# A change to a kernel

A Trainium2 kernel in Tile for eight cores. Each change is traced through the code before it is run; then its result is given, and at the end why.

## The inputs

From the reference program:

~~~python
D_MODEL = 1024
BATCH = 1
SEQ = 512
DEPTH = 2
CONV_WIDTH = 3
A_WIDTH = D_MODEL // 2
A_HEADS = 8
B_WIDTH = D_MODEL // 2
POOL_WINDOWS = (2, 4, 8, 16)
N_POOL_GROUPS = len(POOL_WINDOWS)
POOL_GROUP = B_WIDTH // N_POOL_GROUPS
EVEN_IN = 3 * A_WIDTH + B_WIDTH
HEAD_DIM = 64
N_HEADS = D_MODEL // HEAD_DIM
DILATED_PAIRS = ((128, 1), (512, 4), (2048, 16))
N_REL_BUCKETS = 32
REL_MAX_DISTANCE = 2048
D_FF = 2816
EPS = 1e-6
MASK_VALUE = -1e30
N_EVEN = (DEPTH + 1) // 2
N_ODD = DEPTH // 2
kernel_name = "hybrid_conv_pool_dilated_attn_trunk"
_drawn_inputs = setup_float32
def setup_float32(seed: int = 0) -> dict:
    key = jax.random.key(0)
    ks = jax.random.split(key, 20)
    f32 = jnp.float32
    def nrm(k, shape, scale):
        return jax.random.normal(k, shape, f32) * scale
    return {
        "x": nrm(ks[0], (BATCH, SEQ, D_MODEL), 1.0),
        "rel_bias": nrm(ks[1], (N_REL_BUCKETS, N_HEADS), 0.5),
        "even_norm": 1.0 + nrm(ks[2], (N_EVEN, D_MODEL), 0.02),
        "even_w_in": nrm(ks[3], (N_EVEN, D_MODEL, EVEN_IN), D_MODEL ** -0.5),
        "even_conv_w": nrm(ks[4], (N_EVEN, CONV_WIDTH, A_WIDTH), CONV_WIDTH ** -0.5),
        "even_pool_w": nrm(ks[5], (N_EVEN, N_POOL_GROUPS, POOL_GROUP, POOL_GROUP), POOL_GROUP ** -0.5),
        "even_pool_scale": 1.0 + nrm(ks[6], (N_EVEN, B_WIDTH), 0.02),
        "even_w_out": nrm(ks[7], (N_EVEN, D_MODEL, D_MODEL), D_MODEL ** -0.5),
        "odd_norm": 1.0 + nrm(ks[8], (N_ODD, D_MODEL), 0.02),
        "odd_w_qkv": nrm(ks[9], (N_ODD, D_MODEL, 3 * D_MODEL), D_MODEL ** -0.5),
        "odd_q_norm": 1.0 + nrm(ks[10], (N_ODD, HEAD_DIM), 0.02),
        "odd_k_norm": 1.0 + nrm(ks[11], (N_ODD, HEAD_DIM), 0.02),
        "odd_w_o": nrm(ks[12], (N_ODD, D_MODEL, D_MODEL), D_MODEL ** -0.5),
        "ffn_norm": 1.0 + nrm(ks[13], (DEPTH, D_MODEL), 0.02),
        "ffn_w_up": nrm(ks[14], (DEPTH, D_MODEL, 2 * D_FF), D_MODEL ** -0.5),
        "ffn_conv_w": nrm(ks[15], (DEPTH, CONV_WIDTH, 2 * D_FF), CONV_WIDTH ** -0.5),
        "ffn_conv_b": nrm(ks[16], (DEPTH, 2 * D_FF), 0.02),
        "ffn_w_down": nrm(ks[17], (DEPTH, D_FF, D_MODEL), D_FF ** -0.5),
    }
def setup_float32(seed=0):
    import zlib
    import numpy as np
    out = dict(_drawn_inputs(seed))
    spreads = {}
    factors = {'even_pool_scale': 5.192,
     'odd_norm': 8.0,
     'odd_q_norm': 8.0,
     'odd_k_norm': 8.0,
     'ffn_norm': 3.309,
     'ffn_conv_b': 3.44}
    for name, (base, spread) in spreads.items():
        noise = np.random.default_rng([zlib.crc32(name.encode()), seed]).standard_normal(out[name].shape)
        drawn = base * np.exp(spread * noise) if base else spread * noise
        out[name] = __import__('jax').numpy.asarray(drawn.astype(out[name].dtype))
    for name, factor in factors.items():
        out[name] = (out[name] * factor).astype(out[name].dtype)
    return out
def setup_inputs():
    return {k: jnp.asarray(v).astype(jnp.bfloat16) for k, v in setup_float32(0).items()}
~~~

## The kernel

This version passes the check below. Parts that the changes do not touch are left out, as marked.

~~~python
import math
from contextlib import ExitStack
import numpy as np
from concourse import mybir
import concourse.bass as bass
from concourse.masks import make_identity
G8 = [list(range(8))]
BF = mybir.dt.bfloat16
F16 = mybir.dt.float16
F32 = mybir.dt.float32
ACTF = mybir.ActivationFunctionType
ALU = mybir.AluOpType
S = 512
NC = 4
T = 128
EPS = 1e-6
ALL = ("core_a", "core_b", "hbm")
def input_shard_spec():
# ... lines 19 to 24 stand in the diff
        "ffn_w_down": (None, ALL, None),
        "even_conv_w": (None, None, ALL),
    }
def _bucket(d):
    d = np.asarray(d)
    f = np.maximum(d, 1).astype(np.float32)
    large = 16 + (np.log(f / np.float32(16)) / np.float32(math.log(2048 / 16)) * np.float32(16)).astype(np.int32)
    large = np.minimum(large, 31)
    return np.where(d < 16, d, large)
def _rel_consts():
    e = np.arange(640)
    d = 511 - e
    mult = ((d >= 0) & (d <= 128)).astype(np.float64) + ((d >= 0) & (d % 4 == 0)) + ((d >= 0) & (d % 16 == 0))
    ok = (d >= 0) & (mult > 0)
    add = np.where(ok, np.log(np.maximum(mult, 1.0)), -1e30).astype(np.float32)
# ... lines 40 to 51 left out
        band = ((j - i >= 0) & (j - i < k)).astype(np.float32)
        t[c, :, 0:128] = band / np.minimum(j + 1, k) - (i == j)
        t[c, :, 128:256] = band / k - (i == j)
        t[c, :, 256:384] = (j + 128 - i < k) / np.float32(k)
    return t
class Bank:
    def __init__(self):
        self.uses = 0
        self.phys = None
class Op:
# ... lines 62 to 77 stand in the diff
        o.alts, o.dur, o.eng, o.dma, o.lat = [(eng, dur, fn), *alt], dur, eng, dma, lat
        o.idx, o.succs, o.banks, o.done = len(self.ops), [], [], None
        preds = set()
        for k in r:
            if k in self.lastw:
                preds.add(self.lastw[k])
        for k in w:
            if k in self.lastw:
                preds.add(self.lastw[k])
            preds.update(self.reads.get(k, ()))
        for k in r:
            self.reads.setdefault(k, []).append(o.idx)
        for k in w:
            self.lastw[k] = o.idx
            self.reads[k] = []
        for b in {k for k in (*r, *w) if isinstance(k, Bank)}:
            b.uses += 1
            o.banks.append(b)
        preds.discard(o.idx)
        o.preds = preds
        for p in preds:
            self.ops[p].succs.append(o.idx)
        self.ops.append(o)
    def run(self):
# ... lines 102 to 111 left out
        free = {e: 0.0 for e in self.LAT}
        dma_free = 0.0
        table = None
        banks = [[0.0, i] for i in range(len(self.physical))]
        while ready:
            best = None
            for o in ready:
                need = sum(b.phys is None for b in o.banks)
                if need > len(banks):
                    continue
                t0 = sorted(banks)[need - 1][0] if need else 0.0
                pick = None
                for a in o.alts:
                    e = a[0]
                    t = max(t0, free[e])
                    for p in o.preds:
                        q = ops[p]
                        t = max(t, q.done - (self.LAT[e] - self.SELF[e] if q.eng == e and not q.dma else 0.0))
# ... lines 130 to 136 stand in the diff
                key = (round(pick[0] / 0.06), -o.prio - (self.BOOST if o.banks and not need else 0.0), o.idx)
                if best is None or key < best[0]:
                    best = (key, pick[0], o, pick[1])
            _, t, o, (eng, dur, fn) = best
            ready.remove(o)
            for b in o.banks:
                if b.phys is None:
# ... lines 144 to 150 stand in the diff
            free[eng] = t + dur
            end = t + dur
            if o.dma:
                dma_free = max(dma_free, end + (0.4 if eng == "P" else 0.55)) + o.dma
                end = dma_free
            o.done = end + o.lat + self.LAT[eng]
            for b in o.banks:
                b.uses -= 1
                if b.uses == 0:
                    banks.append([o.done, b.phys])
            fn()
# ... lines 162 to 165 left out
        assert all(o.done is not None for o in ops)
# ... lines 167 to 175 left out
        plan = Planner(banks[:7])
        _record(nc, tc, ins, outs, cp, dp, stack, plan, banks[7])
def _record(nc, tc, ins, outs, cp, dp, stack, plan, spare):
    V, A, P, PE, SP = nc.vector, nc.scalar, nc.gpsimd, nc.tensor, nc.sync
    eng_obj = {"V": V, "A": A, "P": P, "SP": SP}
    out = outs[0]
    ins = {k: v.ap() if hasattr(v, "ap") and callable(getattr(v, "ap")) else v[tuple(slice(None) for _ in v.shape)] for k, v in ins.items()}
    x = ins["x"][0]
    pid = SP.partition_id()
# ... lines 185 to 189 left out
    def ps(b):
        return plan.physical[b.phys]
    def load(dst, src, w, kb, r=(), eng="SP"):
        plan(eng, 0.5, lambda: eng_obj[eng].dma_start(out=dst(), in_=src()), r=r, w=[w], dma=kb / 345.0, lat=0.8)
    def mm(n, fn, r, w, cnt=1):
        plan("PE", cnt * 0.067 * max(n, 64) / 128, fn, r=r, w=w)
    def evac(n, dst, src, r, w, scaled=None):
        kw = {} if scaled is None else {"scale": scaled}
        fa = lambda: A.activation(dst, src(), ACTF.Copy, **kw)
        if scaled is None:
            fv = lambda: V.tensor_copy(out=dst, in_=src())
        else:
            fv = lambda: V.tensor_scalar(out=dst, in0=src(), scalar1=scaled, scalar2=None, op0=ALU.mult)
        plan("A", 0.055 + n / 1200 + (0.11 if scaled is not None else 0.0), fa, r, w,
             alt=[("V", 0.07 + n / 960 + (0.06 if scaled is not None else 0.0), fv)])
    def tt(n, out_, in0, in1, op, r, w):
        plan("V", 0.07 + n / 1920, lambda: V.tensor_tensor(out=out_(), in0=in0(), in1=in1(), op=op), r, w,
# ... lines 207 to 226 stand in the diff
    wo = T_([128, 1024], BF, "wo")
    oh = T_([32, 640], F16, "oh")
    addt = T_([2, 640], F32, "addt")
    rb = T_([32, 2], BF, "rb")
    idb = T_([128, 128], BF, "idb")
    idh = T_([128, 128], F16, "idh")
    ones = T_([128, 128], F16, "ones")
    onesb = T_([128, 1], BF, "onesb")
# ... lines 235 to 241 stand in the diff
    fw = [T_([128, 24], F32, f"fw{l}") for l in range(2)]
    fexp = [T_([128, 2, 6, 128], F16, f"fexp{l}") for l in range(2)]
    xres = T_([128, S], F32, "xres")
    jf = T_([128, 128], F32, "jf")
    ttab = [T_([128, 512], F32, f"ttab{h}") for h in range(2)]
    ra = [[T_([128, 8, T], F16, f"ra{s}_{c}") for c in range(NC)] for s in range(4)]
    xgs = [[T_([128, 8, T], F16, f"xg{s}_{c}") for c in range(NC)] for s in range(3)]
    stss = [[T_([128, 8, 1], F32, f"sts{s}_{c}") for c in range(NC)] for s in range(3)]
    ogs = [T_([128, 8, T], BF, f"og{c}") for c in range(NC)]
    tdr = dp.tile([2, 640], F32, name="tdr")
    def col(i):
        return pc[:, i:i + 1]
    _tmp = {}
    def tmp(shape, dt, name, i, n=2):
        k = (name, i % n)
# ... lines 257 to 263 stand in the diff
        sem = sems.pop()
        def go():
            inc = cc.remote_dma_broadcast_einops(dst, src, remote_sem=sem, rearrange="R p S f -> S p R f")
            cc.wait_inc(sem, inc, acquire=[dst])
        plan("P", 0.1, go, r=r, w=[w], dma=0.73, lat=0.22)
    def all_gather(dst, src, r, w, d=0.73):
        sem = sems.pop()
        def go():
# ... lines 272 to 297 stand in the diff
    row(rows[10:11, :], ins["odd_norm"], 4, "P")
    for i, nm in ((11, "odd_q_norm"), (12, "odd_k_norm")):
        g = ins[nm]
# ... lines 301 to 314 stand in the diff
             ("crow", l), 8, r=["crow"])
    load(lambda: crow[12:16, 0:352],
         lambda: ins["ffn_conv_b"].rearrange("l (h c f) -> l h c f", h=2, c=8)[:, :, bass.ds(pid, 1), :].rearrange("l h c f -> l h (c f)"),
         ("crow", 2), 8, r=["crow"])
    for l in range(2):
        plan("P", 0.4, lambda l=l: P.memset(wu[l][:, :, :, 352:384], 0.0), w=[("wupad", l)])
    def load_ffn(l):
        sv = ins["ffn_w_up"][l].rearrange("(k p) (h c f) -> p k h c f", p=128, h=2, c=8)
        for h in range(2):
            for kk in range(4):
                dst = wu[l][:, kk * 2:kk * 2 + 2, h, 0:352]
                sl = sv[:, kk * 2:kk * 2 + 2, h]
                yield dst, (lambda sl=sl: sl[:, :, bass.ds(pid, 1), :].rearrange("p k c f -> p k (c f)")), ("wu", l, h, kk), 180
# ... lines 328 to 339 stand in the diff
            for kk in range(2):
                gated(wqkv[:, kk * 4:kk * 4 + 4, j, :], lambda j=j, kk=kk: qv[:, kk * 4:kk * 4 + 4, j, bass.ds(pid, 1), :].rearrange("p k c f -> p k (c f)"),
                      ("wqkv", j, kk), 256, after=("vb", 0, 0, 0))
        gated(wo[:], lambda: ins["odd_w_o"][0], "wo", 256, after=("vb", 0, 0, 0))
    b = Bank()
# ... lines 345 to 357 stand in the diff
    for hf in range(2):
        b = Bank()
        mm(512, lambda b=b, hf=hf: PE.matmul(ps(b)[64:128, :], pwt[:], wog[:, hf * 512:hf * 512 + 512], start=True, stop=True), ["pwt", "wog"], [b])
        evac(512, wm[64:128, hf * 512:hf * 512 + 512], lambda b=b: ps(b)[64:128, :], [b], [("wmb", hf)])
    b = Bank()
    for t in range(3):
        mm(16, lambda b=b, t=t: PE.matmul(ps(b)[:, t * 16:t * 16 + 16], crow[:, t * 128:t * 128 + 128], idb[:16, :16], start=True, stop=True),
           ["crow", "idb", ("crow", 0), ("crow", 1), ("crow", 2)], [b])
    for l in range(2):
        for h in range(2):
            def fwc(b=b, l=l, h=h):
                wv = fw[l][:, h * 12:h * 12 + 12].rearrange("p (t w) -> p t w", w=4)
                cvv = ps(b)[:, 0:48].rearrange("p (t r) -> p t r", r=16)
                V.tensor_scalar(out=wv[:, :, 0:3], in0=cvv[:, :, l * 6 + h:l * 6 + h + 5:2], scalar1=1.0, scalar2=None, op0=ALU.mult)
                V.tensor_scalar(out=wv[:, :, 3:4], in0=cvv[:, :, 12 + l * 2 + h:13 + l * 2 + h], scalar1=1.0, scalar2=None, op0=ALU.mult)
            plan("V", 0.15, fwc, [b], [("fw", l, h)])
        for tap in range(2):
            for h in range(2):
                io = lambda l=l, tap=tap, h=h: (fexp[l][:, tap, h * 3:h * 3 + 3], fw[l][:].rearrange("p (t w) -> p t w", w=4)[:, h * 3:h * 3 + 3, tap].unsqueeze(2).to_broadcast([128, 3, 128]))
                plan("P", 0.42, lambda io=io: P.tensor_copy(out=io()[0], in_=io()[1]), [("fw", l, h)], [("fexp", l, tap, h)],
                     alt=[("A", 0.41, lambda io=io: A.activation(io()[0], io()[1], ACTF.Copy))])
    b = Bank()
# ... lines 380 to 386 stand in the diff
        load(lambda: addt[:], lambda: add_d[:], "addt", 5)
        load(lambda: rb[:], lambda: ins["rel_bias"].rearrange("b (c h) -> b c h", h=2)[:, bass.ds(pid, 1), :].rearrange("b c h -> b (c h)"), "rb", 4)
        load(lambda: jf[:], lambda: flip_d[:], "jf", 64)
        for lo, hi in ((0, 512), (512, 640)):
            b = Bank()
            mm((hi - lo), lambda b=b, lo=lo, hi=hi: PE.matmul(ps(b)[0:2, 0:hi - lo], rb[:], oh[:, lo:hi], start=True, stop=True), ["rb", "oh"], [b])
            plan("V", 0.6, lambda b=b, lo=lo, hi=hi: V.tensor_tensor(out=addt[:, lo:hi], in0=ps(b)[0:2, 0:hi - lo], in1=addt[:, lo:hi], op=ALU.add), [b], ["addt"])
        load(lambda: tdr[:], lambda: addt[:], "tdr", 5, r=["addt"])
        for h in range(2):
            tr_, kt = tmp([128, 512], F32, "sn", h)
# ... lines 397 to 404 stand in the diff
            evac(512, part[:, hf * 4:hf * 4 + 4, :], lambda hf=hf: ps(halves[hf])[:].rearrange("p (m t) -> p m t", m=4), [halves[hf]], [(kp, hf)])
        r_ = ra[s][c]
# ... lines 407 to 419 stand in the diff
            def total():
                for k in range(8):
                    PE.matmul(ps(bs)[:, 0:T], idh[:], r_[:, k, :], start=(k == 0), stop=(k == 7))
            mm(128, total, [("ra", s, c), "idh"], [bs], cnt=8)
            plan("V", 0.2, lambda: V.tensor_tensor(out=xr, in0=xr, in1=ps(bs)[:, 0:T], op=ALU.add), [bs], [kx])
        pay, kpay = tmp([128, T], F16, f"pay", c)
        plan("V", 0.2, lambda: V.tensor_scalar(out=pay[:], in0=xr, scalar1=col(gcol), scalar2=None, op0=ALU.mult), [kx, "pc"], [kpay],
             alt=[("A", 0.3, lambda: A.activation(pay[:], xr, ACTF.Copy, scale=col(gcol)))])
        xg = xgs[s][c]
        kg = ("xg", s, c)
        all_gather(xg[:], pay[:], kpay, kg)
        sq, ks = tmp([128, T], BF, "sq", c)
        plan("A", 0.2, lambda: A.activation(sq[:], xr, ACTF.Square), [kx], [ks])
        b = Bank()
        mm(1, lambda: PE.matmul(ps(b)[:, 0:1], sq[:], onesb[:], start=True, stop=True), [ks, "onesb"], [b])
        st, kst = tmp([128, 1], F32, "st", c)
        plan("V", 0.07, lambda: V.tensor_scalar(out=st[:], in0=ps(b)[:, 0:1], scalar1=EPS / 8, scalar2=None, op0=ALU.add), [b], [kst])
# ... lines 437 to 441 left out
        plan("P", 0.5, lambda: P.tensor_tensor(out=rstd[:], in0=ms[:], in1=nhalf[:, 0:1], op=ALU.pow), [kms, "nhalf"], [kr])
        if not need_bc:
            ex, kex = tmp([128, 1], F32, "ex", c, 4)
            plan("V", 0.07, lambda: V.tensor_scalar(out=ex[:], in0=ms[:], scalar1=EPS, scalar2=None, op0=ALU.mult), [kms], [kex])
        if not need_bc:
            return (xg, kg), (ex, kex), (rstd, kr)
        dg, kd = tmp([128, 128], F16, "dg", c)
        plan("V", 0.16, lambda: V.tensor_scalar(out=dg[:], in0=idh[:], scalar1=rstd[:], scalar2=None, op0=ALU.mult), [kr, "idh"], [kd])
        b2 = Bank()
        mm(128, lambda: PE.matmul(ps(b2)[:, 0:T], ones[:], dg[:], start=True, stop=True), [kd, "ones"], [b2])
        rbc, kb = tmp([128, T], F16, f"rbc{s}", c, 4)
        evac(128, rbc[:], lambda: ps(b2)[:, 0:T], [b2], [kb])
        return (xg, kg), (rbc, kb)
    def last(c, xr, kx, r_, kp):
        b = Bank()
        mm(512, lambda: PE.matmul(ps(b)[:, 0:T], xr, idf[:], start=True, stop=False), [kx, "idf", (kp, 0), (kp, 1)], [b])
        def total():
# ... lines 459 to 464 stand in the diff
        all_gather(og[:], ft[:], kt, ("og", c))
        load(lambda: out[0, c * T:(c + 1) * T, :], lambda: og[:].rearrange("p r f -> p (r f)"), ("out", c), 256, r=[("og", c)])
    def project(ws, rk):
        halves = []
        for hf in range(2):
            d = Bank()
            def go(d=d, hf=hf):
                for m in range(4):
                    f0 = (hf * 4 + m) * 128
                    for i, (w, r) in enumerate(ws):
                        PE.matmul(ps(d)[:, m * T:(m + 1) * T], w[:, f0:f0 + 128], r, start=(i == 0), stop=(i == len(ws) - 1))
            mm(128, go, rk, [d], cnt=4 * len(ws))
            halves.append(d)
        return halves
    zb = T_([64, 2 + S], F16, "zb")
    plan("V", 0.06, lambda: V.memset(zb[:, 0:2], 0.0), w=[("zb", -1)])
    Y = T_([128, S], F16, "Y")
    pt = T_([128, NC, 64], F16, "pt")
# ... lines 483 to 526 stand in the diff
            if c:
                PE.matmul(ps(po)[64:128, 0:T], pt[:, c - 1, :], wt[:, 256:384], start=True, stop=False)
            PE.matmul(ps(po)[64:128, 0:T], pt[:, c, :], wt[:, 128:256] if c else wt[:, 0:128], start=(c == 0), stop=True)
        mm(128, pool, [("pt", c), ("pt", c - 1), "wt"], [po], cnt=2)
        evac(128, Y[64:128, t0:t0 + T], lambda: ps(po)[64:128, 0:T], [po], [("Yb", c)])
        hs, kh = tmp([64, T], F16, "hs", c)
        evac(128, hs[:], lambda: ps(pj)[0:64, 0:T], [pj], [kh])
        plan("V", 0.2, lambda: V.tensor_tensor(out=zb[:, 2 + t0:2 + t0 + T], in0=ps(pj)[64:128, 0:T], in1=hs[:], op=ALU.mult), [pj, kh], [("zb", c)])
        y, ky = tmp([64, T], F16, "y", c)
        plan("V", 0.16, lambda: V.tensor_scalar(out=y[:], in0=zb[:, 2 + t0:2 + t0 + T], scalar1=pc[0:64, 15:16], scalar2=None, op0=ALU.mult), [("zb", c), "pc"], [ky])
        plan("V", 0.26, lambda: V.scalar_tensor_tensor(out=y[:], in0=zb[:, 1 + t0:1 + t0 + T], scalar=pc[0:64, 14:15], in1=y[:], op0=ALU.mult, op1=ALU.add), [("zb", c), ("zb", c - 1), "pc"], [ky])
        plan("V", 0.26, lambda: V.scalar_tensor_tensor(out=y[:], in0=zb[:, t0:t0 + T], scalar=pc[0:64, 13:14], in1=y[:], op0=ALU.mult, op1=ALU.add), [("zb", c), ("zb", c - 1), "pc"], [ky])
        plan("V", 0.2, lambda: V.tensor_tensor(out=Y[0:64, t0:t0 + T], in0=ps(pj)[0:64, T:2 * T], in1=y[:], op=ALU.mult), [pj, ky], [("Ya", c)])
        halves = project([(wm[:], Y[:, t0:t0 + T])], [("Ya", c), ("Yb", c), "wma", ("wmb", 0), ("wmb", 1)])
        nxt.append(finish(0, c, halves, 8, True))
    def ffn_chunk(l, s, c, cur, gcol, need_bc):
        t0 = c * T
        (xg, kg), (rbc, kb) = cur
        vb = lambda: big[f"vb{l}"]
        if c == 0:
# ... lines 547 to 553 stand in the diff
        for h in range(2):
            b = Bank()
            hs = slice(h * 3, h * 3 + 3)
            for m in range(3):
                def go(b=b, h=h, m=m):
# ... lines 559 to 566 stand in the diff
            for m in range(h * 3, h * 3 + 3):
                plan("A", 0.387, lambda m=m: A.activation(acc[:, m, :], vb()[:, m, 2 + t0:2 + t0 + T], ACTF.Identity, scale=fw[l][:, m * 4 + 2:m * 4 + 3], bias=fw[l][:, m * 4 + 3:m * 4 + 4]),
                     [("vb", l, h, c), ("fw", l, h)], [(ka, m)],
                     alt=[("V", 0.17, lambda m=m: V.tensor_scalar(out=acc[:, m, :], in0=vb()[:, m, 2 + t0:2 + t0 + T], scalar1=fw[l][:, m * 4 + 2:m * 4 + 3], scalar2=fw[l][:, m * 4 + 3:m * 4 + 4], op0=ALU.mult, op1=ALU.add))])
            am = [(ka, m) for m in range(h * 3, h * 3 + 3)]
            tt(384, lambda hs=hs: t1[:, hs, :], lambda hs=hs: vb()[:, hs, 1 + t0:1 + t0 + T], lambda hs=hs: fexp[l][:, 1, hs], ALU.mult, [*rv, ("fexp", l, 1, h)], [(k1, h)])
            tt(384, lambda hs=hs: t1[:, hs, :], lambda hs=hs: t1[:, hs, :], lambda hs=hs: t2[:, hs, :], ALU.add, [(k2, h)], [(k1, h)])
            tt(384, lambda hs=hs: acc[:, hs, :], lambda hs=hs: acc[:, hs, :], lambda hs=hs: t1[:, hs, :], ALU.add, [(k1, h)], am)
        th, kt = tmp([128, 3, T], F16, "th", c)
        g_, u_ = [(ka, m) for m in range(3)], [(ka, m) for m in range(3, 6)]
        plan("A", 0.45, lambda: A.activation(th[:], acc[:, 0:3, :], ACTF.Silu), g_, [kt], table="silu")
        hb, kh = tmp([128, 3, T], F16, "hb", c)
        tt(384, lambda: hb[:], lambda: th[:], lambda: acc[:, 3:6, :], ALU.mult, [kt, *u_], [kh])
        halves = project([(wd[l][0:kp, kt_, :], hb[0:kp, kt_, :]) for kt_, kp in ((0, 128), (1, 128), (2, 96))], [kh, *(("wd", l, t) for t in range(3))])
        return finish(s, c, halves, gcol, need_bc)
    kT = T_([128, S], F16, "kT")
    vt = T_([128, NC, 128], F16, "vt")
    def attention(c, cur):
        t0 = c * T
# ... lines 586 to 588 left out
        for k4 in range(2):
            def go(k4=k4):
                for k in range(k4 * 4, k4 * 4 + 4):
                    PE.matmul(ps(qp)[:, 0:384], xg[:, k, :], wqkv[:, k].rearrange("p j f -> p (j f)"), start=(k == 0), stop=(k == 7))
            mm(384, go, [kg, *(("wqkv", j, k4) for j in range(3))], [qp], cnt=4)
        sq, ksq = tmp([128, 256], F32, "sqq", c)
        plan("A", 0.3, lambda: A.activation(sq[:], ps(qp)[:, 0:256], ACTF.Square), [qp], [ksq])
        s4, k4_ = tmp([128, 4], F32, "sum4", c)
        plan("V", 0.33, lambda: V.reduce_sum(out=s4[:], in_=sq[:].rearrange("p (a b) -> p a b", a=4), axis=mybir.AxisListType.X), [ksq], [k4_])
        plan("V", 0.13, lambda: V.tensor_scalar(out=s4[:], in0=s4[:], scalar1=1.0 / 64, scalar2=ex[:], op0=ALU.mult, op1=ALU.add), [kex], [k4_])
        r4, kr4 = tmp([128, 4], F32, "r4", c)
        plan("P", 1.0, lambda: P.tensor_tensor(out=r4[:], in0=s4[:], in1=nhalf[:], op=ALU.pow), [k4_, "nhalf"], [kr4])
        qk, kqk = tmp([128, 4, 64], F16, "qk", c)
        plan("V", 0.35, lambda: V.tensor_tensor(out=qk[:], in0=ps(qp)[:, 0:256].rearrange("p (a b) -> p a b", a=4), in1=r4[:].unsqueeze(2).to_broadcast([128, 4, 64]), op=ALU.mult), [qp, kr4], [kqk])
        evac(128, vt[:, c, :], lambda: ps(qp)[:, 256:384], [qp, kr], [("vt", c)], scaled=rstd[:])
        tp_ = Bank()
        for j in range(2):
            mm(128, lambda j=j: PE.matmul(ps(tp_)[:, j * T:(j + 1) * T], qk[:, 2 * j:2 * j + 2, :].rearrange("p a b -> p (a b)"), idh[:], start=True, stop=True), [kqk, "idh"], [tp_])
        qT, kqT = tmp([128, T], F16, "qT", c)
        evac(128, qT[:], lambda: ps(tp_)[:, 0:T], [tp_], [kqT])
        evac(128, kT[:, t0:t0 + T], lambda: ps(tp_)[:, T:2 * T], [tp_, "gqk"], [("kT", c)], scaled=gqk[:])
        op_ = Bank()
        for h in range(2):
            hp = slice(h * 64, h * 64 + 64)
            sp_ = Bank()
            mm(n, lambda hp=hp, sp_=sp_: PE.matmul(ps(sp_)[:, 0:n], qT[hp, :], kT[hp, 0:n], start=True, stop=True), [kqT, *(("kT", j) for j in range(c + 1))], [sp_])
# ... lines 615 to 621 stand in the diff
            rd, krd = tmp([128, 1], F32, "rd", h)
            plan("V", 0.08, lambda rd=rd, den=den: V.reciprocal(out=rd[:], in_=den[:]), [kden], [krd])
            dg, kdg = tmp([128, 128], F16, "dga", h)
            plan("V", 0.16, lambda dg=dg, rd=rd: V.tensor_scalar(out=dg[:], in0=idh[:], scalar1=rd[:], scalar2=None, op0=ALU.mult), [krd, "idh"], [kdg])
            tb = Bank()
            def tps(tb=tb, p_=p_, dg=dg):
                for j in range(c + 1):
                    PE.matmul(ps(tb)[:, j * T:(j + 1) * T], p_[:, j * T:(j + 1) * T], dg[:], start=True, stop=True)
            mm(128, tps, [kp_, kdg], [tb], cnt=c + 1)
            pT, kpT = tmp([128, 512], F16, "pT", h)
            evac(n, pT[:, 0:n], lambda tb=tb: ps(tb)[:, 0:n], [tb], [kpT])
            def pv(hp=hp, pT=pT):
                for j in range(c + 1):
                    PE.matmul(ps(op_)[hp, 0:T], vt[:, j, hp], pT[:, j * T:(j + 1) * T], start=(j == 0), stop=(j == c))
            mm(128, pv, [kpT, *(("vt", j) for j in range(c + 1))], [op_], cnt=c + 1)
        oT, koT = tmp([128, T], F16, "oT", c)
# ... lines 638 to 647 stand in the diff
        plan.chunk, plan.stage = c, 1
        cur.append(ffn_chunk(0, 1, c, nxt[c], 10, False))
    plan.chunk = None
    load_attention()
    nxt = cur
    cur = []
    for c in range(NC):
        plan.chunk, plan.stage = c, 2
        cur.append(attention(c, nxt[c]))
    plan.chunk = None
    for item in load_ffn(1):
        gated(*item, after=("vt", 0))
    for c in range(NC):
# ... lines 661 to 664 stand in the diff
~~~

## The check

Each version is built for the chip and then run in the instruction-level simulator with its race detector on. The run must end, and the outputs must be finite and agree with the reference within bounds. A version can fail by a data race, a semaphore race, a deadlock, NaN or inf, wrong values, a read of memory that it has not written, or a refusal by the build. The simulator fills memory that was never written with NaN and refuses most reads of bytes that still belong to an earlier tile. Tile gives a tile its slot at its first write; tiles of one tag take their slots in the order in which the code first writes them, while other ready work may be reordered; a deadlock over slots is found when the kernel is built.

## Change 1, to the kernel above

~~~diff
--- before.py
+++ after.py
@@ -19,6 +19,7 @@
     return {
         "even_pool_w": (None, ("core_a", "core_b"), "hbm", None),
         "even_pool_scale": (None, ("core_a", "core_b")),
+        "even_norm": (None, ALL),
         "odd_norm": (None, ALL),
         "odd_w_o": (None, ALL, None),
         "ffn_norm": (None, ALL),
@@ -62,16 +63,15 @@
     __slots__ = ("gate", "chunk", "stage", "table", "alts", "dur", "eng", "preds", "succs", "banks", "dma", "lat", "prio", "path", "done", "left", "idx")
 class Planner:
     LAT = {"PE": 0.2, "V": 0.13, "A": 0.15, "P": 0.08, "SP": 0.1}
-    SKEW = (0.0, 0.0, 0.0, 2.0)
-    GATE = 0.3
+    SKEW = (0.0, 0.0, 0.0, 0.0)
     LOAD = 1.3
-    BIAS = {}
+    BIAS = {'P': 0.2, 'V': 0.15}
     BOOST = 0.0
     SELF = {"PE": 0.0, "V": 0.13, "A": 0.13, "P": 0.05, "SP": 0.0}
     def __init__(self, banks):
         self.chunk, self.stage = None, 0
         self.ops, self.lastw, self.reads, self.physical, self.filler = [], {}, {}, banks, None
-    def __call__(self, eng, dur, fn, r=(), w=(), dma=0.0, lat=0.0, alt=(), gate=False, table=None):
+    def __call__(self, eng, dur, fn, r=(), w=(), dma=0.0, lat=0.0, alt=(), gate=None, table=None):
         o = Op()
         o.table = table
         o.gate, o.chunk, o.stage = gate, self.chunk, self.stage
@@ -130,7 +130,7 @@
                     if e == "A" and o.table not in (None, table):
                         t = max(t, free[e] + self.LOAD)
                     if o.gate:
-                        t = max(t, dma_free - self.GATE)
+                        t = max(t, dma_free - o.gate)
                     f = t + a[1] + self.BIAS.get(e, 0.0)
                     if pick is None or f < pick[2]:
                         pick = (t, a, f)
@@ -144,7 +144,9 @@
                     banks.sort()
                     b.phys = banks.pop(0)[1]
             if eng == "PE":
-                for _ in range(int((t - max(free[eng], 0.6)) * 0.6 / (0.43 if t < 7.0 else 0.27))):
+                idle = t - max(free[eng], 2.6)
+                dur += 0.06 if idle > 0.05 else 0.0
+                for _ in range(int(idle * 0.9 / 0.213) if t < 6.5 else int(idle * 0.8 / 0.133)):
                     self.filler()
             o.eng = eng
             table = o.table if eng == "A" and o.table else table
@@ -207,20 +209,21 @@
              alt=[("P", 0.1 + n / 490, lambda: P.tensor_tensor(out=out_(), in0=in0(), in1=in1(), op=op))])
     def T_(shape, dt, name):
         return cp.tile(shape, dt, name=name)
-    xt = [T_([128, 1024], BF, f"xt{c}") for c in range(NC)]
+    xns = [T_([128, 8, T], F16, f"xn{c}") for c in range(NC)]
+    sts0 = [T_([128, 8, 1], F32, f"msts_{c}") for c in range(NC)]
     big = {}
-    big["wi_raw"] = cp.tile([128, 8, 4, 64], BF, name="wi_raw", tag="vb")
+    big["wi_raw"] = T_([128, 8, 4, 64], BF, "wi_raw")
     rows = T_([32, 128], BF, "rows")
-    rown = T_([8, 128], BF, "rown")
+    rown = T_([1, 128], BF, "rown")
     crow = T_([16, 384], BF, "crow")
     xo = T_([128, NC, 128], BF, "xo")
     pw = T_([64, 128], BF, "pw")
     wog = T_([128, 1024], BF, "wog")
     woa = T_([64, 1024], BF, "woa")
     wt = T_([128, 384], F16, "wt")
-    warm = T_([128, 512], BF, "warm")
+    warm = T_([128, 256], BF, "warm")
     idf = T_([128, 128], F32, "idf")
-    pcb = T_([128, 8], BF, "pcb")
+    gown = T_([128, 1], F32, "gown")
     wu = [T_([128, 8, 2, 384], BF, f"wu{l}") for l in range(2)]
     wd = [T_([128, 3, 1024], BF, f"wd{l}") for l in range(2)]
     wqkv = T_([128, 8, 3, 128], BF, "wqkv")
@@ -235,7 +238,6 @@
     nhalf = T_([128, 4], F32, "nhalf")
     dmy = T_([128, 1], F32, "dmy")
     pc = T_([128, 32], F32, "pc")
-    wi = T_([128, 8, 256], F16, "wi")
     gqk = T_([128, 1], F32, "gqk")
     wm = T_([128, 1024], F16, "wm")
     pwt = T_([128, 64], F16, "pwt")
@@ -257,7 +259,7 @@
         if k not in _tmp:
             _tmp[k] = T_(shape, dt, f"{name}_{i % n}")
         return _tmp[k], k
-    every = [t[:] for grp in (*ra, *xgs, *stss, ogs) for t in grp]
+    every = [t[:] for grp in (*ra, *xgs, *stss, ogs, xns, sts0) for t in grp]
     cc = stack.enter_context(tc.collective(replica_groups=G8, shared_outs=every, sems=len(every)))
     sems = list(cc.sems)
     def all_to_all(dst, src, r, w):
@@ -272,26 +274,25 @@
             inc = cc.remote_dma_broadcast_einops(dst, src, remote_sem=sem, repeat="R p f -> S p R f")
             cc.wait_inc(sem, inc, acquire=[dst])
         plan("P", 0.1, go, r=[r], w=[w], dma=d, lat=0.22)
-    plan("V", 0.3, lambda: V.memset(warm[:], 1.0), w=["warm"])
     plan("V", 0.1, lambda: V.memset(rows[:], 0.0), w=["rows"])
     plan("V", 0.06, lambda: V.memset(nhalf[:], -0.5), w=["nhalf"])
     plan("A", 1.4, lambda: A.activation(dmy[:], nhalf[:, 0:1], ACTF.Silu), r=["nhalf"], w=["dmy"], table="silu")
-    plan.filler = lambda: PE.matmul(spare[:], warm[:, 0:128], warm[:], start=True, stop=True)
-    plan("PE", 0.43, plan.filler, r=["warm"], w=["spare"])
+    plan.filler = lambda: PE.matmul(spare[:, 0:256], warm[:, 0:128], warm[:], start=True, stop=True)
     plan("V", 0.21, lambda: V.memset(crow[:], 0.0), w=["crow"])
     plan("P", 1.0, lambda: make_identity(nc, idb[:]), w=["idb"])
     plan("V", 0.1, lambda: V.tensor_copy(out=idh[:], in_=idb[:]), r=["idb"], w=["idh"])
     plan("V", 0.1, lambda: V.memset(ones[:], 1.0), w=["ones"])
     plan("V", 0.06, lambda: V.memset(onesb[:], 1.0 / 1024), w=["onesb"])
     plan("V", 0.2, lambda: V.tensor_copy(out=idf[:], in_=idb[:]), r=["idb"], w=["idf"])
-    load(lambda: xt[0][:], lambda: x[0:128, :], ("xt", 0), 256)
+    for c in range(NC):
+        load(lambda c=c: xo[:, c, :], lambda c=c: x[c * T:(c + 1) * T, :].rearrange("p (r f) -> p r f", f=128)[:, bass.ds(pid, 1), :].rearrange("p r f -> p (r f)"), ("xo", c), 64)
     wi_v = ins["even_w_in"][0].rearrange("(k p) (j c f) -> p k j c f", p=128, j=4, c=8)
     for dst, j in ((0, 0), (1, 2), (2, 1), (3, 3)):
         load(lambda dst=dst: big["wi_raw"][:, :, dst, :],
              lambda j=j: wi_v[:, :, j, bass.ds(pid, 1), :].rearrange("p k c f -> p k (c f)"), ("wi_raw", dst), 256)
     def row(dst, src, i, eng):
         load(lambda: dst, lambda: src, ("row", i), 4, r=["rows"], eng=eng)
-    row(rown[:], ins["even_norm"][0].rearrange("(k f) -> k f", f=128), 0, "A")
+    row(rown[:], ins["even_norm"], 0, "A")
     row(rows[13:16, 0:64], ins["even_conv_w"][0], 1, "A")
     row(rows[16:17, :], ins["even_pool_scale"], 2, "A")
     row(rows[8:10, :], ins["ffn_norm"], 3, "P")
@@ -301,14 +302,11 @@
         row(rows[i:i + 1, :].rearrange("o (h f) -> o h f", h=2), bass.AP(g.tensor, g.offset, [[1, 1], [0, 2], [1, 64]]), i - 6, "P")
     nrow = 7
     rowkeys = [("row", i) for i in range(1, nrow)]
-    for c in range(1, NC):
-        load(lambda c=c: xt[c][:], lambda c=c: x[c * T:(c + 1) * T, :], ("xt", c), 256)
     load(lambda: pw[:], lambda: ins["even_pool_w"][0, 0], "pw", 16)
     w_out = ins["even_w_out"][0]
     load(lambda: wog[:], lambda: w_out[bass.ds((pid // 2) * 128 + 512, 128), :], "wog", 256)
     load(lambda: woa[:], lambda: w_out[bass.ds(pid * 64, 64), :], "woa", 128)
     load(lambda: wt[:], lambda: pool_d[bass.ds(pid, 1)].rearrange("a p f -> (a p) f"), "wt", 96)
-    load(lambda: xo[:], lambda: x.rearrange("(c p) (r f) -> p c r f", p=128, f=128)[:, :, bass.ds(pid, 1), :].rearrange("p c r f -> p c (r f)"), "xo", 256)
     for l in range(2):
         load(lambda l=l: crow[l * 6:l * 6 + 6, 0:352],
              lambda l=l: ins["ffn_conv_w"][l].rearrange("w (h c f) -> w h c f", h=2, c=8)[:, :, bass.ds(pid, 1), :].rearrange("w h c f -> w h (c f)"),
@@ -328,12 +326,16 @@
         for t in range(2):
             yield wd[l][:, t, :], (lambda t=t: ins["ffn_w_down"][l, t * 128:t * 128 + 128]), ("wd", l, t), 256
         yield wd[l][0:96, 2, :], (lambda: ins["ffn_w_down"][l, 256:352]), ("wd", l, 2), 192
-    def gated(dst, sf, key, kb, after=None):
+    def gated(dst, sf, key, kb, after=None, gate=0.8):
         edge = dst[:, 0, 0:1] if len(dst.shape) == 3 else dst[:, 0:1]
-        plan("P", 0.08, lambda: P.memset(edge, 0.0), r=[after] if after else [], w=[key], gate=True)
+        plan("P", 0.08, lambda: P.memset(edge, 0.0), r=[after] if after else [], w=[key], gate=gate)
         load(lambda: dst, sf, key, kb)
-    for item in load_ffn(0):
-        gated(*item)
+    def load_up():
+        for item in list(load_ffn(0))[:8]:
+            gated(*item, gate=1.6)
+    def load_down():
+        for item in list(load_ffn(0))[8:]:
+            gated(*item, after=("Ya", 1), gate=0.6)
     qv = ins["odd_w_qkv"][0].rearrange("(k p) (j c f) -> p k j c f", p=128, j=3, c=8)
     def load_attention():
         for j in range(3):
@@ -345,13 +347,10 @@
     mm(32, lambda b=b: PE.matmul(ps(b)[:, 0:32], rows[:], idb[:32, :32], start=True, stop=True), ["rows", "idb", *rowkeys], [b])
     plan("V", 0.12, lambda b=b: V.tensor_copy(out=pc[:], in_=ps(b)[:, 0:32]), [b], ["pc"])
     b = Bank()
-    mm(8, lambda b=b: PE.matmul(ps(b)[:, 0:8], rown[:], idb[:8, :8], start=True, stop=True), ["idb", ("row", 0)], [b])
-    plan("V", 0.1, lambda b=b: V.tensor_copy(out=pcb[:], in_=ps(b)[:, 0:8]), [b], ["pcb"])
-    for j in range(4):
-        plan("V", 0.6, lambda j=j: V.tensor_tensor(out=wi[:, :, j * 64:j * 64 + 64], in0=big["wi_raw"][:, :, j, :], in1=pcb[:].unsqueeze(2).to_broadcast([128, 8, 64]), op=ALU.mult),
-             ["pcb", ("wi_raw", j)], [("wi", j)], alt=[("P", 1.1, lambda j=j: P.tensor_tensor(out=wi[:, :, j * 64:j * 64 + 64], in0=big["wi_raw"][:, :, j, :], in1=pcb[:].unsqueeze(2).to_broadcast([128, 8, 64]), op=ALU.mult))])
+    mm(1, lambda b=b: PE.matmul(ps(b)[:, 0:1], rown[:], idb[:1, :1], start=True, stop=True), ["idb", ("row", 0)], [b])
+    plan("V", 0.1, lambda b=b: V.tensor_copy(out=gown[:], in_=ps(b)[:, 0:1]), [b], ["gown"])
     plan("V", 0.07, lambda: V.scalar_tensor_tensor(out=gqk[:], in0=col(11), scalar=0.125, in1=col(12), op0=ALU.mult, op1=ALU.mult), ["pc"], ["gqk"])
-    plan("P", 1.0, lambda: P.tensor_copy(out=wm[0:64, :], in_=woa[:]), ["woa"], ["wma"])
+    plan("V", 0.4, lambda: V.tensor_copy(out=wm[0:64, :], in_=woa[:]), ["woa"], ["wma"], alt=[("P", 1.0, lambda: P.tensor_copy(out=wm[0:64, :], in_=woa[:]))])
     b = Bank()
     mm(64, lambda b=b: PE.matmul(ps(b)[:, 0:64], pw[:], idb[:64, :64], start=True, stop=True), ["pw", "idb"], [b])
     plan("V", 0.16, lambda b=b: V.tensor_scalar(out=pwt[:], in0=ps(b)[:, 0:64], scalar1=col(16), scalar2=None, op0=ALU.mult), [b, "pc"], ["pwt"])
@@ -380,7 +379,7 @@
     def go(b=b):
         for c in range(NC):
             PE.matmul(ps(b)[:, c * T:(c + 1) * T], xo[:, c, :], idb[:], start=True, stop=True)
-    mm(128, go, ["xo", "idb"], [b], cnt=4)
+    mm(128, go, [*(("xo", c) for c in range(NC)), "idb"], [b], cnt=4)
     evac(512, xres[:], lambda b=b: ps(b)[:], [b], [("xres", c) for c in range(NC)])
     def rel_tables():
         load(lambda: oh[:], lambda: oh_d[:], "oh", 80)
@@ -397,8 +396,10 @@
             base = tdr[h:h + 1, 0:512]
             load(lambda tr_=tr_: tr_[:], lambda base=base: bass.AP(base.tensor, base.offset, [[1, 128], [1, 512]]), kt, 256, r=["tdr"])
             b = Bank()
-            mm(2048, lambda b=b, tr_=tr_: PE.matmul(ps(b)[:], jf[:], tr_[:], start=True, stop=True), [kt, "jf"], [b])
-            evac(512, ttab[h][:], lambda b=b: ps(b)[:], [b], [("ttab", h)])
+            for lo, hi in ((384, 512), (0, 384)):
+                b = Bank()
+                mm(4 * (hi - lo), lambda b=b, tr_=tr_, lo=lo, hi=hi: PE.matmul(ps(b)[:, 0:hi - lo], jf[:], tr_[:, lo:hi], start=True, stop=True), [kt, "jf"], [b])
+                evac(hi - lo, ttab[h][:, lo:hi], lambda b=b, lo=lo, hi=hi: ps(b)[:, 0:hi - lo], [b], [("ttab", h, lo)])
     def finish(s, c, halves, gcol, need_bc):
         part, kp = tmp([128, 8, T], F16, "part", c)
         for hf in range(2):
@@ -407,13 +408,19 @@
         all_to_all(r_[:], part[:], [(kp, 0), (kp, 1)], ("ra", s, c))
         xr = xres[:, c * T:(c + 1) * T]
         kx = ("xres", c)
-        if gcol is None:
+        if gcol is None and c == NC - 1:
             return last(c, xr, kx, r_, kp)
-        if s == 1 or s == 2:
+        if s != 0:
             q4, kq = tmp([128, 4, T], F16, "q4", c)
             tt(512, lambda: q4[:], lambda: r_[:, 0:4, :], lambda: r_[:, 4:8, :], ALU.add, [("ra", s, c)], [kq])
             plan("V", 0.2, lambda: V.tensor_tensor(out=q4[:, 0:2, :], in0=q4[:, 0:2, :], in1=q4[:, 2:4, :], op=ALU.add), [kq], [kq])
             plan("V", 0.13, lambda: V.tensor_tensor(out=q4[:, 0, :], in0=q4[:, 0, :], in1=q4[:, 1, :], op=ALU.add), [kq], [kq])
+            if gcol is None:
+                fb, kf = tmp([128, T], BF, "fb", c)
+                plan("V", 0.2, lambda: V.tensor_tensor(out=fb[:], in0=xr, in1=q4[:, 0, :], op=ALU.add), [kq, kx], [kf])
+                b = Bank()
+                mm(128, lambda: PE.matmul(ps(b)[:, 0:T], fb[:], idb[:], start=True, stop=True), [kf, "idb"], [b])
+                return store(c, b)
             plan("V", 0.2, lambda: V.tensor_tensor(out=xr, in0=xr, in1=q4[:, 0, :], op=ALU.add), [kq], [kx])
         else:
             bs = Bank()
@@ -459,6 +466,8 @@
             for k in range(8):
                 PE.matmul(ps(b)[:, 0:T], r_[:, k, :], idh[:], start=False, stop=(k == 7))
         mm(128, total, [("ra", 3, c), "idh"], [b], cnt=8)
+        store(c, b)
+    def store(c, b):
         ft, kt = tmp([128, T], BF, "ft", c, 4)
         evac(128, ft[:], lambda: ps(b)[:, 0:T], [b], [kt])
         og = ogs[c]
@@ -483,44 +492,40 @@
     nxt = []
     def mixer(c):
         t0 = c * T
-        junk, kj = tmp([128, 1024], BF, "junk", 0, 1)
-        ss, kss = tmp([128, 2], F32, "ss", c, 4)
-        for hf in range(2):
-            sl = slice(hf * 512, hf * 512 + 512)
-            fa = lambda hf=hf, sl=sl: A.activation(junk[:, sl], xt[c][:, sl], ACTF.Square, scale=1.0 / 32, accum_out=ss[:, hf:hf + 1])
-            plan("A", 0.62, fa, [("xt", c)], [(kj, hf), (kss, hf)])
+        junk, kj = tmp([128, T], F32, "junk", c)
+        ss, kss = tmp([128, 1], F32, "ss", c, 4)
+        plan("V", 0.21, lambda: V.tensor_tensor_reduce(out=junk[:], in0=xo[:, c, :], in1=xo[:, c, :], scale=1.0 / 1024, scalar=EPS / 8, op0=ALU.mult, op1=ALU.add, accum_out=ss[:]), [("xo", c)], [kj, kss])
+        all_gather(sts0[c][:], ss[:], kss, ("sts0", c), 0.02)
+        me, kme = tmp([128, 1], F32, "mme", c, 4)
+        plan("V", 0.08, lambda: V.reduce_sum(out=me[:], in_=sts0[c][:].rearrange("p r o -> p (r o)"), axis=mybir.AxisListType.X), [("sts0", c)], [kme])
         rstd, kr = tmp([128, 1], F32, "mrstd", c, 4)
-        me, kme = tmp([128, 1], F32, "mme", c, 4)
-        plan("V", 0.07, lambda: V.tensor_scalar(out=me[:], in0=ss[:, 0:1], scalar1=ss[:, 1:2], scalar2=EPS, op0=ALU.add, op1=ALU.add), [(kss, 0), (kss, 1)], [kme])
         plan("P", 0.5, lambda: P.tensor_tensor(out=rstd[:], in0=me[:], in1=nhalf[:, 0:1], op=ALU.pow), [kme, "nhalf"], [kr])
         dg, kd = tmp([128, 128], F16, "mdg", c)
         plan("V", 0.16, lambda: V.tensor_scalar(out=dg[:], in0=idh[:], scalar1=rstd[:], scalar2=None, op0=ALU.mult), [kr, "idh"], [kd])
-        xn, kxn = tmp([128, 8, T], F16, "xn0", c)
-        for hf in range(2):
-            b = Bank()
-            def go(b=b, hf=hf):
-                for k in range(4):
-                    PE.matmul(ps(b)[:, k * T:(k + 1) * T], xt[c][:, (hf * 4 + k) * 128:(hf * 4 + k + 1) * 128], dg[:], start=True, stop=True)
-            mm(128, go, [("xt", c), kd], [b], cnt=4)
-            dst = xn[:, hf * 4:hf * 4 + 4, :]
-            src = lambda b=b: ps(b)[:].rearrange("p (m t) -> p m t", m=4)
-            evac(512, dst, src, [b], [(kxn, hf)])
+        b = Bank()
+        mm(128, lambda b=b: PE.matmul(ps(b)[:, 0:T], xo[:, c, :], dg[:], start=True, stop=True), [("xo", c), kd], [b])
+        pay, kpay = tmp([128, T], F16, "mpay", c)
+        evac(128, pay[:], lambda b=b: ps(b)[:, 0:T], [b, "gown"], [kpay], scaled=gown[:])
+        xn = xns[c]
+        kxn = ("xn", c)
+        all_gather(xn[:], pay[:], kpay, kxn)
+        wi = lambda k, a, b: big["wi_raw"][:, k, a:b, :].rearrange("p j f -> p (j f)")
         pj = Bank()
         for m in range(2):
             for k4 in range(2):
                 def go(m=m, k4=k4):
                     for k in range(k4 * 4, k4 * 4 + 4):
                         if m == 0:
-                            PE.matmul(ps(pj)[:, 0:T], wi[:, k, 0:128], xn[:, k, :], start=(k == 0), stop=(k == 7))
+                            PE.matmul(ps(pj)[:, 0:T], wi(k, 0, 2), xn[:, k, :], start=(k == 0), stop=(k == 7))
                         else:
-                            PE.matmul(ps(pj)[0:64, T:2 * T], wi[:, k, 128:192], xn[:, k, :], start=(k == 0), stop=(k == 7))
-                mm(128, go, [(kxn, k4), *((("wi", 0), ("wi", 1)) if m == 0 else (("wi", 2),))], [pj], cnt=4)
+                            PE.matmul(ps(pj)[0:64, T:2 * T], wi(k, 2, 3), xn[:, k, :], start=(k == 0), stop=(k == 7))
+                mm(128, go, [kxn, *((("wi_raw", 0), ("wi_raw", 1)) if m == 0 else (("wi_raw", 2),))], [pj], cnt=4)
         pq = Bank()
         for k4 in range(2):
             def go(k4=k4):
                 for k in range(k4 * 4, k4 * 4 + 4):
-                    PE.matmul(ps(pq)[:, 0:64], xn[:, k, :], wi[:, k, 192:256], start=(k == 0), stop=(k == 7))
-            mm(64, go, [(kxn, k4), ("wi", 3)], [pq], cnt=4)
+                    PE.matmul(ps(pq)[:, 0:64], xn[:, k, :], wi(k, 3, 4), start=(k == 0), stop=(k == 7))
+            mm(64, go, [kxn, ("wi_raw", 3)], [pq], cnt=4)
         evac(64, pt[:, c, :], lambda: ps(pq)[:, 0:64], [pq], [("pt", c)])
         po = Bank()
         def pool():
@@ -547,7 +552,7 @@
             def alloc():
                 big[f"vb{l}"] = cp.tile([128, 6, 2 + S], F16, name=f"vb{l}", tag="vb")
                 V.memset(big[f"vb{l}"][:, :, 0:2], 0.0)
-            plan("V", 0.07, alloc, [], [*(("wi_raw", j) for j in range(4)), *(("vb", 0, h, cc_) for h in range(2) for cc_ in range(NC) if l), *(("vb", l, h, cc_) for h in range(2) for cc_ in range(-1, NC))])
+            plan("V", 0.07, alloc, [], [*(("vb", 0, h, cc_) for h in range(2) for cc_ in range(NC) if l), *(("vb", l, h, cc_) for h in range(2) for cc_ in range(-1, NC))])
         acc, ka = tmp([128, 6, T], F16, "acc", c)
         t1, k1 = tmp([128, 6, T], F16, "t1", c)
         t2, k2 = tmp([128, 6, T], F16, "t2", c)
@@ -559,8 +564,13 @@
                     for k in range(8):
                         PE.matmul(ps(b)[:, m * T:(m + 1) * T], wu[l][:, k, h, m * 128:(m + 1) * 128], xg[:, k, :], start=(k == 0), stop=(k == 7))
                 mm(128, go, [kg, *(("wu", l, h, kk) for kk in range(4)), ("wupad", l)], [b], cnt=8)
-            plan("V", 0.47, lambda b=b, hs=hs: V.tensor_tensor(out=vb()[:, hs, 2 + t0:2 + t0 + T], in0=ps(b)[:, 0:384].rearrange("p (m t) -> p m t", m=3),
-                 in1=rbc[:].unsqueeze(1).to_broadcast([128, 3, T]), op=ALU.mult), [b, kb], [("vb", l, h, c)])
+            if h == 0:
+                raw, kraw = tmp([128, 3, T], F16, "raw", c)
+                evac(384, raw[:], lambda b=b: ps(b)[:, 0:384].rearrange("p (m t) -> p m t", m=3), [b], [kraw])
+                tt(384, lambda: vb()[:, 0:3, 2 + t0:2 + t0 + T], lambda: raw[:], lambda: rbc[:].unsqueeze(1).to_broadcast([128, 3, T]), ALU.mult, [kraw, kb], [("vb", l, h, c)])
+            else:
+                plan("V", 0.47, lambda b=b, hs=hs: V.tensor_tensor(out=vb()[:, hs, 2 + t0:2 + t0 + T], in0=ps(b)[:, 0:384].rearrange("p (m t) -> p m t", m=3),
+                     in1=rbc[:].unsqueeze(1).to_broadcast([128, 3, T]), op=ALU.mult), [b, kb], [("vb", l, h, c)])
             rv = [("vb", l, h, c), ("vb", l, h, c - 1)]
             plan("P", 0.87, lambda hs=hs: P.tensor_tensor(out=t2[:, hs, :], in0=vb()[:, hs, t0:t0 + T], in1=fexp[l][:, 0, hs], op=ALU.mult), [*rv, ("fexp", l, 0, h)], [(k2, h)],
                  alt=[("V", 0.27, lambda hs=hs: V.tensor_tensor(out=t2[:, hs, :], in0=vb()[:, hs, t0:t0 + T], in1=fexp[l][:, 0, hs], op=ALU.mult))])
@@ -615,7 +625,7 @@
             sn, ksn = tmp([128, 512], F32, "sn", h)
             nm, knm = tmp([128, 1], F32, "nm", h)
             plan("V", 0.1 + n / 960, lambda sp_=sp_, sn=sn, nm=nm, h=h: V.tensor_tensor_reduce(out=sn[:, 0:n], in0=ps(sp_)[:, 0:n], in1=ttab[h][:, 384 - t0:512], scale=-1.0, scalar=3e38, op0=ALU.add, op1=ALU.min, accum_out=nm[:]),
-                 [sp_, ("ttab", h)], [ksn, knm])
+                 [sp_, ("ttab", h, 384), *([("ttab", h, 0)] if c else [])], [ksn, knm])
             p_, kp_ = tmp([128, 512], F16, "p", h)
             den, kden = tmp([128, 1], F32, "den", h)
             plan("A", 0.28 + n / 1200, lambda p_=p_, sn=sn, nm=nm, den=den: A.activation(p_[:, 0:n], sn[:, 0:n], ACTF.Exp, scale=-1.0, bias=nm[:], accum_out=den[:]), [ksn, knm], [kp_, kden], table="exp")
@@ -638,10 +648,12 @@
         evac(128, oT[:], lambda: ps(op_)[:, 0:T], [op_], [koT])
         halves = project([(wo[:], oT[:])], [koT, "wo"])
         return finish(2, c, halves, 9, True)
+    load_up()
     for c in range(NC):
         plan.chunk = c
         mixer(c)
     plan.chunk = None
+    load_down()
     rel_tables()
     cur = []
     for c in range(NC):
@@ -661,4 +673,7 @@
         plan.chunk, plan.stage = c, 3
         ffn_chunk(1, 3, c, cur[c], None, False)
     with tc.manual_schedule():
+        V.memset(warm[:], 1.0)
+        for _ in range(9):
+            plan.filler()
         plan.run()
~~~

### Trace

1. Hunks, in order.
 - Spec: `even_norm` is sharded `(None, ALL)`.
 - Planner: `SKEW`, `BIAS`, a per-op `gate`, a new filler count.
 - Tiles: `xns` (4), `sts0` (4), `wi_raw` on its own tag, `rown` [1,128], `warm` 256 columns, `gown`; `xt`, `pcb`, `wi` removed.
 - Collective: `every` gains 8 tiles.
 - Start: warm memset and first fillers move next to `plan.run()`; `xo` loads split per chunk.
 - Loads: `gated` takes a gate; `load_up` and `load_down`.
 - `gown` replaces `pcb` and `wi`; `wma` may run on V or P.
 - `ttab` is built in two ranges.
 - `finish` covers the final stage for c=0..2; `store` is new.
 - Mixer: distributed norm, two gathers per chunk.
 - FFN: `raw` for h=0; `vb` alloc loses the `wi_raw` keys.

2. Planner. `idle = t - max(free[eng], 2.6)` can be negative, for example t=1.0 gives -1.6; `int(...)` is then -1 and `range` is empty. `dur` is a local from the unpacking, so `dur += 0.06` is legal. `gate=None` makes `if o.gate` false, and gated ops pass 0.8, 1.6 or 0.6. `self.GATE` has no remaining use in the printed lines. These numbers change issue order, the engine picked among an op's alternatives, the bank an op gets and the filler count; the keys must carry program order, and that is checked below.

3. Warm-up. `V.memset(warm[:], 1.0)` comes first in program order, then nine `PE.matmul(spare[:, 0:256], warm[:, 0:128], warm[:], ...)`. Stationary is [128,128], moving [128,256], output 1 KiB per partition in a bank of 2 KiB. Is `warm` read unwritten by a filler? All fillers follow the memset in code order, and the tracked read-after-write puts the semaphore there. `spare` is `banks[7]` and the planner has `banks[:7]`, so only PE touches that bank.

4. `rown`. Core r holds 128 gains, row [1,128]; `row(rown[:], ins["even_norm"], 0, "A")` has the same form as `odd_norm` with the same `ALL` split. The matmul reads `rown[:]` (K=1) and `idb[:1, :1]`, giving [128,1]; its keys are `"idb"` and `("row", 0)`. All 128 elements are written by the DMA. `gown` follows under key `"gown"`, read by the `pay` evacuation with `[b, "gown"]`. Closed.

5. `xo`. Chunk c loads `x[c*T:(c+1)*T, :]`, column block pid, into `xo[:, c, :]` under `("xo", c)`. The residual transpose lists all four keys; the mixer uses its own. No printed line still asks for `"xo"`, `"xt"`, `"pcb"` or `("wi", j)`.

6. Mixer arithmetic. `tensor_tensor_reduce` with mult, add, scale 1/1024 and scalar EPS/8: the attention use has `scalar=3e38` with min, so the scalar is the starting value. One core gives sum(x²)/1024 + EPS/8 over its 128 features; eight gathered values add to mean(x²)+EPS. `me` reduces `sts0[c]` viewed as [128,8], then pow -0.5. Both inputs are the same SBUF slice, so they start in one quadrant and the Vector hang condition is absent.
 The matmul gives out[f,t] = xo[t,f]·rstd[t], and gain `gown[f]` sits on the partition axis, which is f. The F16 `pay` is gathered by `R p f -> S p R f`, so `xn[:, k, :]` is feature block k, matching `(k p)` in `wi_v`.

7. Projection. `wi(k, 0, 2)` is `big["wi_raw"][:, k, 0:2, :]` flattened to 128 columns; old `wi[:, k, 0:128]` held slots 0 and 1. `wi(k, 2, 3)` is old 128:192 and `wi(k, 3, 4)` old 192:256. Keys: `wi_raw` 0 and 1, then 2, then 3. Within bank `pj`, group m=0 finishes k=7 before m=1 starts, because each `mm` writes `[pj]`. The second `start` clears bits over the bank, but the first group is complete by then and the data stays. BF weights with F16 activations occur in both operands' existing uses, such as `wu` with `xg`.

8. Gathers. `every` counts 16 + 12 + 12 + 4 + 4 + 4 = 52, and `sems=len(every)`. Pops: 16 all_to_all, 24 in `finish` for stages 0 to 2, 4 `og`, 4 `sts0`, 4 `xn` = 52. Every gather has its own semaphore, each used once, so mixed increments cannot satisfy a wait. Does a remote write hit a buffer with an earlier tenant? `xns` and `sts0` have unique names in `cp`, each written once and read afterwards under `("xn", c)` or `("sts0", c)`. The inside of `cc` is not printed. Sources: `ss` has 4 copies, and `mpay` 2, whose rewrite follows the gather's read of `kpay`.

9. `vb` tag. Is dropping `("wi_raw", j)` from `alloc` safe? `wi_raw` is now `T_(..., "wi_raw")`, outside tag `vb`. The tag has vb0 then vb1; for l=1 the alloc still writes all `("vb", 0, h, cc_)`, so every recorded reader of vb0 is issued before. Space: `xt` -8 KiB, `wi` -4 KiB, `xn0` -4 KiB, against `xns` +8 KiB, `wi_raw` +4 KiB, `raw` +1.5 KiB and small ones; no growth.

10. Weight loads. `list(load_ffn(0))[:8]` is 2×4 `wu` pieces; the remainder is three `wd` pieces. `sl=sl` and `t=t` bind, and the last lambda's `l` is the generator's argument. `load_up` is recorded before the FFN readers. `load_down` waits on `("Ya", 1)`, which mixer(1) has recorded already. `wupad` columns 352:384 are separate from 0:352.

11. `ttab`. Pieces 384:512 and 0:384 use separate banks. c=0 reads `[384:512]`, key 384; c=1 reads 256:512 and asks for both; c=3 reads 0:512 with both. All columns are written before their reads. The leftover `b = Bank()` has no use and takes no bank.

12. FFN. For h=0 the bank is copied to F16 `raw`, then `tt` multiplies by `rbc`. The P alternative reads only SBUF, so the GpSimd PSUM prohibition stated by the Trainium skill's PSUM page holds. `raw` is x·gain·W without rstd; with gain near 3.3 and weight scale 1/32 it is of the order of a few times the residual rms, far below the F16 limit. Key `("vb", l, 0, c)` is written as before. The h=0 bank no longer waits for `rbc`, which lowers planner bank pressure.

13. `finish`, s=3. c=0..2: `q4` tree, `fb` = xr + q4 in BF, matmul with `idb` gives fb transposed, [t,f], then `store`. The output was BF anyway, and the transpose of BF values is exact. `fb` reads `kq` and `kx`. c=3 goes to `last`, then `store`. `store` is defined before any call runs. The branch returns before `b` is rebound, so the lambda sees the right bank.

14. Weighing. No fault was found. The riskiest new access is the remote write into `xns` and `sts0` early in the kernel, closed by a dedicated semaphore per gather, `cc.wait_inc(sem, inc, acquire=[dst])` and unique slots. Remaining doubt lies in the unprinted collective code and in planner bank exhaustion under the new order. The forecast is a pass.

Verdict before the run: it passes the check (chance of passing: 84 in 100).

### Result

The version passed the check.

## Why change 1 passed

A near version deadlocked:

~~~text
concourse.bass_interp.DeadlockException: Deadlock detected!
Tile sts0_0_116 (needed by I-205, InstRemoteDMABroadcastHostgenTriggerAnt from kernel.py::263) is waiting for a slot of tag 'sts0_0' (without tag= or offset=, a tile's tag is its name) of pool 'const' (bufs=1); all of that tag's slots are held by sts0_0_187.
Tile sts0_1_117 (needed by I-205, InstRemoteDMABroadcastHostgenTriggerAnt from kernel.py::263) is waiting for a slot of tag 'sts0_1' (without tag= or offset=, a tile's tag is its name) of pool 'const' (bufs=1); all of that tag's slots are held by sts0_1_188.
[cut]
~~~

From that version to this one:

~~~diff
--- before.py
+++ after.py
@@ -64,5 +64,5 @@
 class Planner:
     LAT = {"PE": 0.2, "V": 0.13, "A": 0.15, "P": 0.08, "SP": 0.1}
-    SKEW = (0.0, 0.0, 0.0, 2.0)
+    SKEW = (0.0, 0.0, 0.0, 0.0)
     LOAD = 1.3
     BIAS = {'P': 0.2, 'V': 0.15}
@@ -211,5 +211,5 @@
         return cp.tile(shape, dt, name=name)
     xns = [T_([128, 8, T], F16, f"xn{c}") for c in range(NC)]
-    sts0 = [T_([128, 8, 1], F32, f"sts0_{c}") for c in range(NC)]
+    sts0 = [T_([128, 8, 1], F32, f"msts_{c}") for c in range(NC)]
     big = {}
     big["wi_raw"] = T_([128, 8, 4, 64], BF, "wi_raw")
~~~

The place that could most easily have broken is the naming of the new statistics tiles. `T_` makes every tile in the one pool with `name=name`. The message gives the rule: without a tag a tile's tag is its name, and pool 'const' has `bufs=1`. Two tiles of one name therefore share a single slot.

The kernel already builds `stss` with `f"sts{s}_{c}"`, so s=0 gives `sts0_0` to `sts0_3`. The near version named the new list `f"sts0_{c}"`, the same four names. Both lists go into `every` as `shared_outs`. The message shows `sts0_0_116` and `sts0_1_117` waiting for slots held by `sts0_0_187` and `sts0_1_188`, and I-205, a remote broadcast trigger, needing the waiting pair. The printed code makes 71 tiles from the first mixer statistics tile up to, but not counting, the first `stss` tile, and 187 - 116 is 71, so 116 and 117 are the mixer tiles and 187 and 188 the `stss` ones; why I-205 needs several at once is likely the collective's hold on all shared outputs, not shown by the message.

In the passing version `f"msts_{c}"` gives `msts_0` to `msts_3`, which no other printed name equals, so each of the 52 tiles has its own slot. `xn0` to `xn3` also stand alone. The diff also sets the last entry of `SKEW` to 0.0; its use is not in the printed lines, and it leaves tile names and slots as they were, so the rename is what separates the tags that the message names.

On a chip. No chip run of this version is shown, and a pass in the simulator leaves that open.

The trace in hindsight. The forecast was right. Step 8 carried it, with "`xns` and `sts0` have unique names in `cp`": true, but asserted without setting `msts_` against the `f"sts{s}_{c}"` of `stss`, the one comparison that mattered.

Step 2 is false in "`int(...)` is then -1": with t=1.0 and idle -1.6, -1.6 × 0.9 / 0.213 is about -6.76, so `int` gives -6. The range is still empty.

The counts of 52 tiles and 52 pops agree, but 12 of the 24 `finish` gathers, those into `stss`, stand in left-out lines. The starting value in step 6 was inferred from the attention use. The pass settles the doubt about bank exhaustion, and, for the simulator only, the doubt about the collective.

To carry over. When a change adds named tiles to a single-buffer pool whose default tag is the name, expand every f-string name, old and new, and check that no two coincide, above all among tiles handed together to a collective.
